# Gated linear attention, short convolution and squared-ReLU MLP layers with layer norms

A Trainium2 kernel in Tile, and a series of changes to it. Each change is traced through the code, then its result is given.

The kernel first runs a gated linear attention layer over 1,024 prompt tokens and 32 sample tokens, head by head, in three token groups, with fp32 products formed from high and low float32r parts. Then `mlp`, `conv` and `mlp` run as seven-product block multiplications (`UP`, `DOWN`) that move activations between the SBUF arrays `Z` and `Z2`. TensorE accumulates in PSUM, VectorE and ScalarE evacuate and normalise, and the sync and gpsimd queues load weights and store results. Deferred work is queued by `after` as chains of steps, and each chain's steps are emitted in order, by `tick` when they come due on `clock`, a running estimate of TensorE time, or by `need` at once. Tile pools with a fixed number of slots and tracked reads and writes order the engines once the code has been emitted.

## The inputs

The reference program's inputs, by name, type and shape:

~~~text
x_prompt: float32 [1, 1024, 1024]
x_sample: float32 [8, 4, 1024]
state_gla: float32 [1, 8, 4, 128, 256]
state_conv: float32 [1, 8, 2, 1024]
gla_w_in: float32 [1, 1024, 3088]
gla_w_gate_up: float32 [1, 16, 512]
gla_b_gate: float32 [1, 512]
gla_norm_g: float32 [1, 4, 256]
gla_w_o: float32 [1, 1024, 1024]
conv_w_in: float32 [1, 1024, 3072]
conv_w_conv: float32 [1, 3, 1024]
conv_w_out: float32 [1, 1024, 1024]
mlp_w_up: float32 [2, 1024, 4096]
mlp_w_down: float32 [2, 4096, 1024]
ln1_g: float32 [2, 1024]
ln1_b: float32 [2, 1024]
ln2_g: float32 [2, 1024]
ln2_b: float32 [2, 1024]
~~~

## The kernel

This version passes the check below. Parts that the changes do not touch are left out, as marked.

~~~python
import math
from contextlib import ExitStack
import concourse.bass as bass
import concourse.tile as tile
from concourse import mybir
from concourse.masks import make_identity
from concourse._compat import with_exitstack
F32 = mybir.dt.float32
F32R = mybir.dt.float32r
U8 = mybir.dt.uint8
AF = mybir.ActivationFunctionType
ALU = mybir.AluOpType
PSUM = bass.MemoryType.PSUM
P = 128
D = 1024
KC = D // P
SEQ = 1024
NSEQ = 8
LSEQ = 4
NS = NSEQ * LSEQ
NTOK = SEQ + NS
TGS = [(0, 384), (384, 384), (768, 288)]
TT = [(t * P, P) for t in range(8)] + [(SEQ, NS)]
H = 4
DK = 128
DV = 256
RANK = 16
CH = 64
TAU = 16.0
DFF = 4096
ALPHA = 4 ** 0.25
LN_EPS = 1e-5
RMS_EPS = 1e-6
RINGW = 392
NRING = 8
KB = 1
PE_GHZ = 2.24
WARM = 8
D_VAR, D_RSTD, D_FIN = 6000, 500, 1000
NW = 4
STEP = 800
NT = 264
TH = 2 * NT
NB = 8
AHEAD = 2
UP = (1, 2, 5, 6, 3, 7, 4)
DOWN = (7, 1, 6, 4, 2, 5, 3)
def f32(ap):
    return ap.bitcast(F32)
@with_exitstack
def hybrid_step(ctx, tc, x_prompt, x_sample, state_gla, state_conv, gla_w_in, gla_w_gate_up, gla_b_gate,
# ... lines 52 to 55 left out
    V, A, G, PE = nc.vector, nc.scalar, nc.gpsimd, nc.tensor
    count = [0]
    const = ctx.enter_context(tc.tile_pool(name="const", bufs=1))
    zp = ctx.enter_context(tc.tile_pool(name="zp", bufs=1))
    glac = ctx.enter_context(ExitStack())
    gx = glac.enter_context(tc.tile_pool(name="gx", bufs=1))
    psp = glac.enter_context(tc.tile_pool(name="psp", bufs=8, space=PSUM))
    rawp = glac.enter_context(tc.tile_pool(name="rawp", bufs=3))
    wp = glac.enter_context(tc.tile_pool(name="wp", bufs=NW))
    ringp = glac.enter_context(tc.tile_pool(name="ringp", bufs=NRING))
    small = glac.enter_context(tc.tile_pool(name="small", bufs=2))
    def nm(s):
        count[0] += 1
        return f"{s}{count[0]}"
    def ps():
        return psp.tile([P, 512], F32, tag="ps", name=nm("ps"))
    def ring():
        return ringp.tile([P, RINGW], F32, tag="ring", name=nm("ring"))
    def raw():
        return rawp.tile([P, D], F32, tag="raw", name=nm("raw"))
    ones_r = const.tile([P, P], F32R, name="ones_r")
    ident = const.tile([P, P], F32, name="ident")
    cbuf = const.tile([P, 288], F32, name="cbuf")
    make_identity(nc, ident)
    epst = {}
    for e in (LN_EPS, RMS_EPS):
        epst[e] = const.tile([P, 1], F32, name=f"eps{len(epst)}")
        V.memset(epst[e], e)
    ones_d = gx.tile([P, P], F32, name="ones_d")
    V.memset(ones_d, 1.0 / D)
    V.tensor_copy(ones_r, ones_d)
    XH = [gx.tile([P, KC, n], F32R, name=f"XH{i}") for i, (_, n) in enumerate(TGS)]
    XL = [gx.tile([P, KC, n], F32R, name=f"XL{i}") for i, (_, n) in enumerate(TGS)]
    zflat = zp.tile([P, KC * NTOK], F32, name="Z")
    Z = zflat.rearrange("p (k n) -> p k n", n=NTOK)
    ACC = [Z[:, :, t0:t0 + n] for t0, n in TGS]
    gconst = glac.enter_context(tc.tile_pool(name="gconst", bufs=1))
# ... lines 93 to 97 left out
    mask_p = gconst.tile([P, P], U8, name="mask_p")
# ... lines 99 to 102 left out
    blk = gconst.tile([NS, NSEQ], F32, name="blk")
    G.affine_select(blk, blk0, pattern=[[LSEQ, NSEQ]], compare_op=ALU.is_ge, fill=0.0, base=LSEQ - 1,
                    channel_multiplier=-1)
    mask_sf = ring()[:NS, :NS]
    V.tensor_tensor(mask_sf.rearrange("p (s l) -> p s l", l=LSEQ),
                    mask_f[:NS, :NS].rearrange("p (s l) -> p s l", l=LSEQ),
                    blk.unsqueeze(2).to_broadcast([NS, NSEQ, LSEQ]), op=ALU.mult)
    mask_s = gconst.tile([NS, NS], U8, name="mask_s")
    V.tensor_copy(mask_s, mask_sf)
    reset = gconst.tile([P, 384 + NS], mybir.dt.bfloat16, name="reset")
    V.memset(reset, 1.0)
    V.memset(reset[:, 0:384].rearrange("p (c t) -> p c t", t=CH)[:, :, 0:1], 0.0)
    V.memset(reset[:, 384:].rearrange("p (c t) -> p c t", t=LSEQ)[:, :, 0:1], 0.0)
    sT = [gconst.tile([P, P], F32, name=f"sT{i}") for i in range(2)]
    for s_ in sT:
        V.memset(s_, 0.0)
    sTs = gconst.tile([P, NS], F32, name="sTs")
    V.memset(sTs, 0.0)
    seq0, seq1 = (ring()[:, :8].rearrange("p (g j) -> p g j", j=2) for _ in range(2))
    G.affine_select(seq0, ones[:, :8].rearrange("p (g j) -> p g j", j=2), pattern=[[-36, 4], [-16, 2]],
                    compare_op=ALU.is_ge, fill=0.0, base=0, channel_multiplier=1)
    G.affine_select(seq1, seq0, pattern=[[36, 4], [16, 2]], compare_op=ALU.is_ge, fill=0.0, base=LSEQ - 1,
                    channel_multiplier=-1)
    seq = gconst.tile([P, 2], F32, name="seq")
    V.tensor_add(seq, seq1[:, 0, :], seq1[:, 1, :])
    for g in (2, 3):
        V.tensor_add(seq, seq, seq1[:, g, :])
    units = []
    w_in = gla_w_in[0]
    wi = w_in.rearrange("(k p) c -> p k c", p=P)
    def add(src, shape, centered=False):
        units.append((src, shape, centered))
    for h in range(H):
        for base in (0, 512):
            add(wi[:, :, base + h * DK:base + (h + 1) * DK], [KC, P])
        for half in range(2):
            add(wi[:, half * 4:half * 4 + 4, 1024 + h * DV:1024 + (h + 1) * DV], [4, DV])
        for m in range(2):
            c0 = 2048 + h * DV + m * P
            add(wi[:, :, c0:c0 + P], [KC, P])
        for m in range(2):
            r0 = h * DV + m * P
            add(gla_w_o[0, r0:r0 + P, :], [KC, P], True)
    ready = []
    issued = [0]
    def issue():
# ... lines 149 to 153 left out
        if len(src.shape) == 2:
            src = src.rearrange("p (a b) -> p a b", b=shape[1])
        nc.sync.dma_start(rv, src)
        hi = wp.tile([P, D], F32R, tag="whi", name=nm("whi"))
        lo = wp.tile([P, D], F32R, tag="wlo", name=nm("wlo"))
        if centered:
            mean = small.tile([P, 1], F32, tag="wmean", name=nm("wmean"))
# ... lines 161 to 169 left out
    def take():
        return ready.pop(0)
    clock = [0.0]
    later = []
    def cost(n, passes):
        clock[0] += passes * (n / PE_GHZ + 3.0)
    def after(key, *steps):
        later.append([clock[0] + steps[0][0], key, list(steps)])
    def run_one(chain):
        chain[2].pop(0)[1]()
        if chain[2]:
            chain[0] = clock[0] + chain[2][0][0]
        else:
            later.remove(chain)
    def tick():
        for chain in list(later):
            while chain[2] and chain[0] <= clock[0]:
                run_one(chain)
    def need(key):
        for chain in list(later):
            while chain[1] == key and chain[2]:
                run_one(chain)
    def mm(out, w, x, start=True, stop=True):
        PE.matmul(out, w, x, start=start, stop=stop)
        cost(out.shape[-1], 4)
    def mm3(out, wh, wl, xh, xl, first, last):
        PE.matmul(out, wh, xh, start=first, stop=False)
        PE.matmul(out, wh, xl, start=False, stop=False)
        PE.matmul(out, wl, xh, start=False, stop=last)
        cost(out.shape[-1], 3)
    def proj(unit, tg):
        wh, wl = unit
        n = TGS[tg][1]
        need(("x", tg))
        acc = ps()
        for k in range(KC):
            mm3(acc[:, :n], wh[:, k, :], wl[:, k, :], XH[tg][:, k, :], XL[tg][:, k, :], k == 0, k == KC - 1)
        tick()
        return acc
    def accumulate(us, hs, tg, first=False, last=None):
        n = TGS[tg][1]
        z = ACC[tg]
        while last is not None and tg in waiting:
            need(("centered", waiting[0]))
        sums = [None, None]
# ... lines 215 to 234 left out
    def explog():
        if table[0] != "explog":
            tc.keep_in_program_order(A.preload_act_table_set("natural_log_exp_and_others"))
            table[0] = "explog"
    def rstd_of(var_ps, n, eps, scale=1.0):
        v = ring()
        V.tensor_scalar(v[:, :n], var_ps[:, :n], scale, eps, op0=ALU.mult, op1=ALU.add)
# ... lines 242 to 250 left out
    def mean_over(src, n):
        hi = ringp.tile([P, RINGW], F32R, tag="ring", name=nm("ring"))
        lo = ringp.tile([P, RINGW], F32R, tag="ring", name=nm("ring"))
        V.tensor_copy(hi[:, :n], src[:, :n])
        V.tensor_sub(lo[:, :n], src[:, :n], f32(hi[:, :n]))
        def product():
            out = ps()
            PE.matmul(out[:, :n], ones_r, hi[:, :n], start=True, stop=False)
            PE.matmul(out[:, :n], ones_r, lo[:, :n], start=False, stop=True)
            cost(n, 2)
            return out
        return product
    def layer_norm(tg, sums, pg, pb):
# ... lines 264 to 266 left out
        if tg == 2:
            V.tensor_add(cbuf, sums[0][:, :n], sums[1][:, :n])
            return
        def split():
            V.tensor_add(sums[0][:, :n], sums[0][:, :n], sums[1][:, :n])
            box["mean"] = mean_over(sums[0], n)
        def var():
            box["var"] = box["mean"]()
        def rstd():
            box["rstd"] = rstd_of(box["var"], n, LN_EPS)
        def finish(k):
            pair = z[:, k:k + 2, :]
            V.tensor_tensor(pair, pair, box["rstd"][:, :n].unsqueeze(1).to_broadcast([P, 2, n]), op=ALU.mult)
            for i in (k, k + 1):
                A.activation(z[:, i, :], z[:, i, :], AF.Identity, scale=par[:, pg + i:pg + i + 1],
                             bias=par[:, pb + i:pb + i + 1])
        after(("x", tg), (1500, split), (D_VAR - 1500, var), (D_RSTD, rstd), *[(D_FIN, lambda k=k: finish(k)) for k in range(0, KC, 2)])
    waiting = []
    def center(tg):
        waiting.append(tg)
        if len(waiting) == 1:
            center_next()
    def center_next():
        tg = waiting[0]
        n = TGS[tg][1]
        z = ACC[tg]
        box = {}
        def total():
            need(("x", tg))
            s = box["s"] = small.tile([P, 384], F32, tag="s", bufs=1, name=nm("s"))
            G.tensor_add(s[:, :n], z[:, 0, :], z[:, 1, :])
            for k in range(2, KC):
                G.tensor_add(s[:, :n], s[:, :n], z[:, k, :])
        def split():
            box["mean"] = mean_over(box["s"], n)
        def mean():
            box["mu"] = box["mean"]()
        def less(k):
            pair = z[:, k:k + 2, :]
            V.tensor_tensor(pair, pair, box["mu"][:, :n].unsqueeze(1).to_broadcast([P, 2, n]), op=ALU.subtract)
        def done():
            waiting.pop(0)
            if waiting:
                center_next()
# ... lines 311 to 354 left out
    wg2 = ringp.tile([P, RINGW], F32R, tag="ring", name="wg2")[:, :KC * 2 * RANK].rearrange("p (k r) -> p k r", k=KC)
# ... lines 356 to 364 left out
    w_gate = gconst.tile([96, H * DK], F32R, name="w_gate")
# ... lines 366 to 377 left out
    par = const.tile([P, row], F32, name="par")
# ... lines 379 to 381 left out
    gl = [gconst.tile([96, n], F32R, name=f"gl{i}") for i, (_, n) in enumerate(TGS)]
    with tc.tile_pool(name="gp", bufs=3) as gp:
        def gt(tag, shape, bufs=3, dt=F32):
            return gp.tile(shape, dt, tag=tag, bufs=bufs, name=nm(tag))
        def segments(tg):
            return [(0, 384, CH)] if tg < 2 else [(0, 256, CH), (256, 288, LSEQ)]
# ... lines 388 to 459 left out
        def rms(h, tg, o):
            n = TGS[tg][1]
            box = {}
            def squares():
                box["a"], box["b"] = ring(), ring()
                A.activation(box["a"][:, :n], o[:, 0, :n], AF.Square)
                A.activation(box["b"][:, :n], o[:, 1, :n], AF.Square)
                (V if tg == 2 else G).tensor_add(box["a"][:, :n], box["a"][:, :n], box["b"][:, :n])
            def split():
                box["mean"] = mean_over(box["a"], n)
            def var():
                box["var"] = box["mean"]()
            def norm():
                rstd = rstd_of(box["var"], n, RMS_EPS, D // DV)
                for m in range(2):
                    ncol = col["norm_g"] + h * 2 + m
                    V.scalar_tensor_tensor(o[:, m, :n], o[:, m, :n], par[:, ncol:ncol + 1], rstd[:, :n],
                                           op0=ALU.mult, op1=ALU.mult)
            after(("rms", tg), (300, squares), (1500, split), (1500, var), (500, norm))
# ... lines 479 to 493 left out
        def core(h, qkk, uv, dec, o):
# ... lines 495 to 498 left out
            def early(t):
                tg, off, tn = t // 3, (t % 3) * P, TT[t][1]
                sl = slice(off, off + tn)
                q_, k_, kk_, qx = qkk[tg]
                pk2 = ps()
                if t < 8:
                    PE.transpose(pk2[:, :P], kk_[:, sl], ident)
                    k2t = [gt(f"k2{i}", [P, P], b, F32R) for i, b in (("h", 2), ("l", KB))]
                    V.tensor_copy(k2t[0], pk2[:, :P])
                    V.tensor_sub(k2t[1], pk2[:, :P], f32(k2t[0]))
                else:
                    kk4 = ring()[:, :P]
                    V.tensor_copy(kk4.rearrange("p (g t) -> p g t", g=4),
                                  kk_[:, sl].unsqueeze(1).to_broadcast([P, 4, NS]))
                    PE.transpose(pk2[:, :P], kk4, ident)
                    k2t = ring()[:, :2 * P]
                    for j in range(2):
                        V.tensor_scalar(k2t[:, j * P:(j + 1) * P], pk2[:, :P], seq[:, j:j + 1], None, op0=ALU.mult)
                psc = ps()
                mm(psc[:tn, :tn], k_[:, sl], q_[:, sl])
                if t < 8:
                    st = sT[t % 2]
                    V.copy_predicated(st, mask_p, psc[:, :P])
                    px = ps()
                    mm(px[:CH, :CH], k_[:, off:off + CH], qx[:, off + CH:off + P])
                    A.copy(st[0:CH, CH:P], px[:CH, :CH])
                else:
                    st = sTs
                    V.copy_predicated(st[:NS, :], mask_s, psc[:NS, :NS])
                return k2t, st
            def values(t):
                tg, off, tn = t // 3, (t % 3) * P, TT[t][1]
                sl = slice(off, off + tn)
                pv = ps()
                for k in range(KC):
                    wh, wl = uv[k // 4]
                    mm3(pv[:tn, :DV], XH[tg][:, k, sl], XL[tg][:, k, sl], wh[:, k % 4, :], wl[:, k % 4, :], k == 0,
                        k == KC - 1)
                vt = gt("vt", [P, DV], 2)
                if t == 8:
                    for g in range(4):
                        (V.tensor_copy, A.copy)[g % 2](vt[g * NS:(g + 1) * NS, :], pv[:NS, :DV])
                else:
                    A.copy(vt[:tn, :], pv[:tn, :DV])
                tick()
                return vt
            def chunks(t, k2t, st, vt):
                tg, off = t // 3, (t % 3) * P
                qx = qkk[tg][3]
                pkv = ps()
                vh, vl = gt("vh", [P, DV], 1, F32R), gt("vl", [P, DV], 1, F32R)
                G.tensor_copy(vh, vt)
                G.tensor_sub(vl, vt, f32(vh))
                mm3(pkv[:, :DV], k2t[0], k2t[1], vh, vl, True, True)
                S = state["S"]
                po = [ps(), ps()]
                for m in range(2):
                    mm(po[m][:, :P], vt[:, m * P:(m + 1) * P], st, stop=S is None)
                    if S is not None:
                        mm(po[m][:, :P], S[:, m * P:(m + 1) * P], qx[:, off:off + P], start=False)
                Sn = gt("S", [P, DV], 2)
                if S is None:
                    V.tensor_copy(Sn, pkv[:, :DV])
                else:
                    V.scalar_tensor_tensor(Sn, S, dec2[:, t:t + 1], pkv[:, :DV], op0=ALU.mult, op1=ALU.add)
                state["S"] = Sn
                for m in range(2):
                    A.copy(o[tg][:, m, off:off + P], po[m][:, :P])
            def sample(k2t, st, vt):
                tg, off = 2, 256
                q_ = qkk[tg][0]
                box = []
                def outputs():
                    po = ps()
                    for m in range(2):
                        ms = slice(m * P, (m + 1) * P)
                        mm(po[:, m * NS:(m + 1) * NS], vt[:, ms], st, stop=False)
                        for i in range(NSEQ):
                            c = i * LSEQ
                            mm(po[:, m * NS + c:m * NS + c + LSEQ], s0[i // 4][:, i % 4, ms],
                               q_[:, off + c:off + c + LSEQ], start=False, stop=i == NSEQ - 1)
                    A.copy(o[tg][:, :, off:off + NS], po[:, :2 * NS].rearrange("p (m t) -> p m t", t=NS))
                    rms(h, tg, o[tg])
                    after(("states",), (STEP, products), *[(STEP, lambda j=j: state(j)) for j in range(2)])
                def products():
                    box.extend(ps() for _ in range(4))
                    for j in range(2):
                        for g in range(4):
                            gs = slice(g * NS, (g + 1) * NS)
                            mm(box[g][:, j * DV:(j + 1) * DV], k2t[gs, j * P:(j + 1) * P], vt[gs, :])
                def state(j):
                    for g in range(4):
                        S = s0[j][:, g, :]
                        V.scalar_tensor_tensor(S, S, dec[:, 16 + 4 * j + g:17 + 4 * j + g],
                                               box[g][:, j * DV:(j + 1) * DV], op0=ALU.mult, op1=ALU.add)
                    nc.gpsimd.dma_start(gla_s[0, 4 * j:4 * j + 4, h].rearrange("s p v -> p s v"), s0[j])
                after(("sample",), (0, outputs))
            s0 = []
            e = early(0)
            vt = values(0)
            for t in range(9):
                if t == 5:
                    for half in range(2):
                        s0.append(raw().rearrange("p (s v) -> p s v", v=DV))
                        nc.gpsimd.dma_start(s0[half],
                                            state_gla[0, half * 4:half * 4 + 4, h].rearrange("s p v -> p s v"))
                if t < 8:
# ... lines 606 to 610 left out
                if t < 8:
                    chunks(t, *e, vt)
                    if t == 7:
                        nc.gpsimd.dma_start(gla_p[0, 0, h], state["S"])
                else:
                    sample(*e, vt)
                if t in (2, 5):
                    rms(h, t // 3, o[t // 3])
# ... lines 619 to 652 left out
            def out(tg, hs=hs, uo=uo, h=h, last=last):
                accumulate(uo, hs[tg], tg, first=h == 0, last=(col["ln1g"], col["ln1b"]) if last else None)
                if tg == 2:
                    issue()
                    issue()
# ... lines 658 to 679 left out
    def pool(name, **kw):
        return tc.tile_pool(name=name, bufs=1, reuse_waits="tile", **kw)
# ... lines 682 to 686 left out
    z2 = work.tile([P, KC * NTOK], F32, name="Z2")
    Z2 = z2.rearrange("p (k n) -> p k n", n=NTOK)
    SB = work.tile([P, NB, 512], F32, name="SB")
    cst = cbuf[:, 0:KC * 16].rearrange("p (j s) -> p j s", s=16)
    cnew = cbuf[:, KC * 16:KC * 34].rearrange("p (j s) -> p j s", s=18)
    HQ = {}
    def quads(p_, *qs):
        for q in qs:
            HQ[q] = [p_.tile([P, TH], F32, name=nm(f"H{q}_")) for s in range(NB)]
    quads(hp, 11, 22)
    quads(htop, 21, 12)
    def two(ap):
        return ap.rearrange("p (a b) -> p a b", b=NT)
    def ps2():
        return psq.tile([P, 1024], F32, tag="ps2", bufs=4, name=nm("pq"))
    def cols(ps_):
        return ps_.rearrange("p (a b) -> p a b", b=512)[:, :, 0:NT]
    def wt():
        return work.tile([P, 512], F32, tag="raw", bufs=6, name=nm("raw"))
    def tt():
        return work.tile([P, TH], F32, tag="tt", bufs=2, name=nm("tt"))
    def big():
        return work.tile([P, 4, TH], F32, tag="big", bufs=1, name=nm("big"))
    def split(src, n, tag, bufs, p_=work):
        p_ = p_[0] if isinstance(p_, list) else p_
        hi = p_.tile([P, n], F32R, tag=tag + "h", bufs=bufs, name=nm(tag + "h"))
        lo = p_.tile([P, n], F32R, tag=tag + "l", bufs=bufs, name=nm(tag + "l"))
        w = src.shape[-1]
        A.copy(hi[:, :w], src)
        V.tensor_sub(lo[:, :w], src, f32(hi[:, :w]))
        return hi, lo
    def load(queue, dst, src, **kw):
        if len(src.shape) == 3:
            dst = dst.rearrange("p (a b) -> p a b", b=src.shape[2])
        queue.dma_start(dst, src, **kw)
    def tq(t, i, j, k):
        return t[:, i * 4 + k, j * TH:(j + 1) * TH]
    def product(out, wh, wl, bh, bl, first, last, tiles=(0, 1), at=0):
        for i, (w, b) in enumerate(((wh, bh), (wh, bl), (wl, bh))):
            for n in tiles:
                c = at + n * 512
                PE.matmul(out[:, c:c + NT], w, b[:, n * NT:(n + 1) * NT], start=first and i == 0, stop=last and i == 2)
                cost(NT, 1)
    class Unit:
        def __init__(self, quad, plan, slot, *where):
            kind, self.blocks, self.leads = plan
            self.quad, self.slot, self.where = quad, slot, where or ("w", 3)
# ... lines 734 to 740 left out
        def ready(self):
            return self.behind is None or self.behind.parts is not None
# ... lines 743 to 754 left out
        def issue_all(self):
            while self.issued < len(self.blocks):
                self.issue()
        def split(self):
            self.issue_all()
            dst = SB[:, self.slot, :] if self.dst is None else self.dst
            self.parts = split(dst, 512, *self.where)
            return self.parts
    def last_tokens():
        n, z = TGS[2][1], ACC[2]
        room = big()
        v, y, t = (room.rearrange("p a b -> p (a b)")[:, i * n:(i + 1) * n] for i in range(3))
        box = {}
        def split_():
            box["parts"] = split(cbuf, TH, "b", 5)
        def var():
            box["var"] = ps2()[:, 0:n]
            for i, part in enumerate(box["parts"]):
                PE.matmul(box["var"], ones_r, part[:, 0:n], start=i == 0, stop=i == 1)
            cost(n, 2)
        def rstd_():
            V.tensor_scalar(v, box["var"], LN_EPS, None, op0=ALU.add)
            A.activation(y, box["var"], AF.Ln, bias=epst[LN_EPS])
            A.activation(y, y, AF.Exp, scale=-0.5)
            V.tensor_mul(t, y, y)
            V.scalar_tensor_tensor(t, t, -0.5, v, op0=ALU.mult, op1=ALU.mult)
            V.scalar_tensor_tensor(y, t, 1.5, y, op0=ALU.add, op1=ALU.mult)
        def finish(k):
            pair = z[:, k:k + 2, :]
            V.tensor_tensor(pair, pair, y.unsqueeze(1).to_broadcast([P, 2, n]), op=ALU.mult)
            for i in (k, k + 1):
                A.activation(z[:, i, :], z[:, i, :], AF.Identity, scale=par[:, col["ln1g"] + i:col["ln1g"] + i + 1],
                             bias=par[:, col["ln1b"] + i:col["ln1b"] + i + 1])
        after(("x", 2), (3000, split_), (3000, var), (3000, rstd_),
              *[(3000, lambda k=k: finish(k)) for k in range(0, KC, 2)])
    in_sb = {}
    ONE, TWO, SUM, ON1, ON2 = (11000,), (15000, 9000), (21000, 14000), (12000,), (17000, 9000)
    WUP = {1: ("raw", (11,), ONE), 2: ("raw", (12,), ONE), 5: ("sum", (21, 22), SUM), 6: ("on", (11,), ON1),
           3: ("on", (12,), ON1), 7: ("sum", (11, 21), SUM), 4: ("raw", (22,), ONE)}
    WDOWN = {7: ("raw", (11, 21), TWO), 1: ("raw", (11,), ONE), 6: ("raw", (11, "SB"), TWO), 4: ("raw", (22,), ONE),
             2: ("raw", (12,), ONE), 5: ("on", (), ()), 3: ("on", (11, 12), ON2)}
    EARLY = ("sum", (21, 22), SUM)
    steps = []
    def step(prep, work_, done, n=0, units=()):
        steps.append((prep, work_, done, n * 122, units))
    def hook(fn):
        step(None, None, fn)
    def up(x, pairs, relu):
        def blocks(prod, box):
            if prod == 1:
                return [split(tq(x, 0, 0, k), TH, "b", 5) for k in range(4)]
            if prod == 2:
                return [split(tq(x, 1, 0, k), TH, "b", 5) for k in range(4)]
            if prod == 3:
                return [split(tq(x, 1, 1, k), TH, "b", 5) for k in range(4)]
            out = []
            for k in range(4):
# ... lines 812 to 831 left out
            def final(h, sign):
                if relu:
                    A.activation(h, h, AF.Relu, scale=sign)
                    A.activation(h, h, AF.Square)
# ... lines 836 to 873 left out
                def work_(b2=b2):
                    acc = b2["acc"] = ps2()
                    wh, wl = b2["w"]
                    for k in range(4):
                        bh, bl = b2["b"][k]
                        product(acc, wh[:, k * P:(k + 1) * P], wl[:, k * P:(k + 1) * P], bh, bl, k == 0, k == 3)
# ... lines 880 to 883 left out
    def down(z, pairs, last, final=False):
        def block(prod, s, part=slice(0, TH)):
            h11, h12, h21, h22 = (HQ[q][s] for q in (11, 12, 21, 22))
            src = {7: h12, 1: h11, 6: h11, 4: h12, 2: h21, 5: h11, 3: h22}[prod]
# ... lines 888 to 924 left out
        def done_part(prod, j, n, acc):
            p = cols(acc)
            z12, z22 = (z[:, i * 4 + 2 * j:i * 4 + 2 * j + 2, TH + n * NT:TH + (n + 1) * NT] for i in range(2))
            V.tensor_add(z12, z12, p)
            if prod == 5:
                V.tensor_sub(z22, z22, p)
        box = {}
        n = len(pairs)
        groups = [[i] for i in range(n - 2)] + [[n - 2, n - 1]]
        def down_units(prod, g, *where):
            us = [Unit(pairs[i][1], WDOWN[prod], pairs[i][0], *where) for i in g]
            return us, [Unit(pairs[i][1], EARLY, pairs[i][0]) for i in g if prod == 1]
        for prod in DOWN[:5] if last else DOWN:
            accs = {}
            for g in groups:
                b2 = {}
                us, more = down_units(prod, g)
                def prep(prod=prod, g=g, b2=b2, us=us):
                    for i, u in zip(g, us):
                        b2[i] = u.split(), block(prod, pairs[i][0])
                def work_(g=g, b2=b2, accs=accs):
                    for m in range(4):
                        if 0 in g:
                            accs[m] = ps2()
                        for i in g:
                            (wh, wl), (bh, bl) = b2[i]
                            c = slice(m * P, (m + 1) * P)
                            product(accs[m], wh[:, c], wl[:, c], bh, bl, i == 0, i == n - 1)
                def finish(prod=prod, g=g, accs=accs):
                    if n - 1 in g:
                        for m in range(4):
                            done(prod, m, accs[m])
                step(prep, work_, finish, 24 * len(g), us + more)
            if prod in hooks:
                hook(hooks.pop(prod))
        if not last:
            return
        wbox = []
        for prod in DOWN[5:]:
            ws = {}
            for t in range(2):
                accs = {}
                for g in groups:
                    b2 = {}
                    us = down_units(prod, g, "r", NB, wbox)[0] if t == 0 else []
                    def prep(prod=prod, t=t, g=g, b2=b2, ws=ws, us=us):
                        if not wbox:
                            top.close()
                            wbox.append(top.enter_context(pool("wres")))
                        for i, u in zip(g, us):
                            ws[i] = u.split()
                        for i in g:
                            b2[i] = block(prod, pairs[i][0], slice(t * NT, (t + 1) * NT))
                    def work_(t=t, g=g, b2=b2, ws=ws, accs=accs):
                        for m in range(4):
                            if 0 in g and m % 2 == 0:
                                accs[m // 2] = ps2()
                            for i in g:
                                (wh, wl), (bh, bl) = ws[i], b2[i]
                                c = slice(m * P, (m + 1) * P)
                                product(accs[m // 2], wh[:, c], wl[:, c], bh, bl, i == 0, i == n - 1, (0,), m % 2 * 512)
                    def finish(prod=prod, t=t, g=g, accs=accs):
                        if n - 1 in g:
                            for j in range(2):
                                done_part(prod, j, t, accs[j])
# ... lines 990 to 992 left out
        def again():
            top.close()
            quads(top.enter_context(pool("htop")), 21, 12)
        if not final:
            hook(again)
    def rstd(pt, tn, p_):
        stats = p_.tile([P, 2, V.BN_STATS_DIM], F32, tag="stats", bufs=2, name=nm("stats"))
        for i in range(2):
            V.bn_stats(stats[:tn, i, :], pt[:tn, i * 512:i * 512 + 512])
        mv = p_.tile([P, V.BN_AGGR_DIM], F32, tag="mv", bufs=2, name=nm("mv"))
        V.bn_aggr(mv[:tn, :], stats[:tn, :, :])
        rs = p_.tile([P, 4], F32, tag="rs", bufs=2, name=nm("rs"))
# ... lines 1005 to 1012 left out
        return mv[:tn, 0:1], y, nb
    def turned(z, t0, tn):
        pt = ps2()
        for k in range(KC):
            PE.transpose(pt[:tn, k * P:(k + 1) * P], z[:, k, t0:t0 + tn], ident)
            cost(P, 2)
        return pt
    HT = [(t * P, min(P, TH - t * P)) for t in range(5)]
    ybox = {}
    def norm(z, th, tiles, pg, pb):
        def front(t, box):
            t0, tn = HT[t]
            if (th, t) == (0, 0):
                ybox.clear()
                ybox["y"] = big().rearrange("p a b -> p (a b)")
            ybox.get(t % 2, lambda: None)()
            ybox[t % 2] = lambda: back(t, box)
            yt = box["y"] = ybox["y"][:, t % 2 * D:(t % 2 + 1) * D]
            pt = turned(z, th * TH + t0, tn)
            _, r, nb = rstd(pt, tn, work)
            A.activation(yt[:tn, :], pt[:tn, :], AF.Identity, scale=r, bias=nb)
        def back(t, box):
            if box.pop("due", None) is None:
                return
            t0, tn = HT[t]
            pt = ps2()
            for k in range(KC):
                PE.transpose(pt[:, k * P:k * P + tn], box["y"][:tn, k * P:(k + 1) * P], ident[:tn, :tn])
                cost(tn, 2)
            for k in range(KC):
                o, i = z[:, k, th * TH + t0:th * TH + t0 + tn], pt[:, k * P:k * P + tn]
                g, b = par[:, pg + k:pg + k + 1], par[:, pb + k:pb + k + 1]
                if k % 2:
                    A.activation(o, i, AF.Identity, scale=g, bias=b)
                else:
                    V.tensor_scalar(o, i, g, b, op0=ALU.mult, op1=ALU.add)
        boxes = {t: {"due": True} for t in tiles}
        todo_ = []
        for i, t in enumerate(tiles):
            todo_.append((2000 if i else 300, lambda t=t: front(t, boxes[t])))
            if i:
                todo_.append((800, lambda t=tiles[i - 1]: back(t, boxes[t])))
        todo_.append((3000, lambda t=tiles[-1]: back(t, boxes[t])))
        after(("ln", th), *todo_)
    def norms(z, pg, pb):
        hooks[2] = lambda: norm(z, 0, (0, 1, 2, 3, 4), pg, pb)
        hooks[3, 0] = lambda: norm(z, 1, (0, 1), pg, pb)
        hooks[3, 1] = lambda: norm(z, 1, (2, 3, 4), pg, pb)
    def start_sum(z, x):
        for k in range(KC):
            A.mul(z[:, k, :], x[:, k, :], ALPHA)
    def mlp(layer, x, z):
        wu = mlp_w_up[layer].rearrange("(k p) c -> p k c", p=P)
        wd = mlp_w_down[layer]
        hooks[6] = lambda: start_sum(z, x)
        for b in range(2):
            pu, pd = [], []
            for s in range(NB):
                c = [(b * NB + s + 16 * i) * P for i in range(2)]
                def qu(ij, c=c):
                    i, j = ij // 10 - 1, ij % 10 - 1
                    return wu[:, j * 4:j * 4 + 4, c[i]:c[i] + P]
                def qd(ij, c=c):
                    i, j = ij // 10 - 1, ij % 10 - 1
                    return wd[c[j]:c[j] + P, i * 512:i * 512 + 512]
                pu.append((s, qu))
                pd.append((s, qd))
            up(x, pu, True)
            if b == 1:
                if layer == 0:
                    norms(z, col["ln2g"], col["ln2b"])
                else:
                    hooks[2] = ending
                    hooks[3, 0] = lambda: after(("end",), (500, lambda: rows_out(4)), (3500, lambda: rows_out(5)))
            down(z, pd, b == 1, layer == 1)
    def conv(x, z):
        cw = conv_w_in[0].rearrange("(k p) c -> p k c", p=P)
        base = {"b": 0, "c": D, "h": 2 * D}
        hooks[2] = states_in
        hooks[6] = lambda: start_sum(z, x)
        def taps(row, j, cg, hh, bg, sign):
            w = [par[:, col["conv"] + i * KC + j:col["conv"] + i * KC + j + 1] for i in range(3)]
            u = cg
            for t in range(2):
                V.tensor_mul(u[t], cg[t], hh[t])
                v = hh[t]
                A.activation(v, u[t], AF.Copy, scale=w[2])
            npr = SEQ - TH
            def add(o, i, k):
                V.scalar_tensor_tensor(o, i, w[k], o, op0=ALU.mult, op1=ALU.add)
            add(hh[0][:, 1:TH], u[0][:, 0:TH - 1], 1)
            add(hh[0][:, 2:TH], u[0][:, 0:TH - 2], 0)
            add(hh[1][:, 1:npr], u[1][:, 0:npr - 1], 1)
            add(hh[1][:, 2:npr], u[1][:, 0:npr - 2], 0)
            add(hh[1][:, 0:1], u[0][:, TH - 1:TH], 1)
            add(hh[1][:, 0:2], u[0][:, TH - 2:TH], 0)
            vs, us, st = (a.rearrange("p (s l) -> p s l", s=NSEQ) for a in (hh[1][:, npr:], u[1][:, npr:], cst[:, j, :]))
            add(vs[:, :, 1:4], us[:, :, 0:3], 1)
            add(vs[:, :, 2:4], us[:, :, 0:2], 0)
            add(vs[:, :, 0:1], st[:, :, 1:2], 1)
            add(vs[:, :, 0:2], st, 0)
            G.tensor_copy(cnew[:, j, 0:2], u[1][:, npr - 2:npr])
            G.tensor_copy(cnew[:, j, 2:].rearrange("p (s w) -> p s w", w=2), us[:, :, 2:4])
            for t in range(2):
                V.scalar_tensor_tensor(bg[t], hh[t], sign, bg[t], op0=ALU.mult, op1=ALU.mult)
        def quad_in(kind, j):
            def q(ij):
                i, k = ij // 10 - 1, ij % 10 - 1
                c = base[kind] + (j + 4 * i) * P
                return cw[:, k * 4:k * 4 + 4, c:c + P]
            return q
        def quad_out(j):
            def q(ij):
                i, k = ij // 10 - 1, ij % 10 - 1
                r = (j + 4 * k) * P
                return conv_w_out[0, r:r + P, i * 512:i * 512 + 512]
            return q
        for g in range(2):
            js = (2 * g, 2 * g + 1)
            gate = (4, 5) if g == 0 else (6, 7)
            pairs = [(gate[i], quad_in("b", j)) for i, j in enumerate(js)]
            pairs += [(i, quad_in("c", j)) for i, j in enumerate(js)]
            pairs += [(2 + i, quad_in("h", j)) for i, j in enumerate(js)]
            def rows(r, js=js, gate=gate):
                for i, j in enumerate(js):
                    q = ((11, 12), (21, 22))[r]
                    taps(r, j + 4 * r, *([HQ[a][s] for a in q] for s in (i, 2 + i, gate[i])), (1.0, -1.0)[r])
            hooks[3] = lambda rows=rows: rows(0)
            hooks[4] = lambda rows=rows: rows(1)
            up(x, pairs, False)
        hooks[1] = states
        norms(z, col["ln1g"] + KC, col["ln1b"] + KC)
        down(z, [(4 + j, quad_out(j)) for j in range(4)], True)
    def states_in():
        pc = ps2()
        for half in range(2):
            r = wt()
            hs = slice(half * 512, half * 512 + 512)
            nc.sync.dma_start(r[:2 * NSEQ, :], state_conv[0].rearrange("s w d -> (s w) d")[:, hs])
            for j in range(4):
                c = (half * 4 + j) * 16
                PE.transpose(pc[:, c:c + 16], r[:16, j * P:(j + 1) * P], ident[:16, :16])
        V.tensor_copy(cst, pc[:, :KC * 16].rearrange("p (j s) -> p j s", s=16))
    def states():
        for half in range(2):
            pc, cout = ps2(), wt()
            for j in range(4):
                PE.transpose(pc[:18, j * P:(j + 1) * P], cnew[:, half * 4 + j, :], ident)
            A.copy(cout[:18, :], pc[:18, 0:512])
            hs = slice(half * 512, half * 512 + 512)
            nc.gpsimd.dma_start(conv_p[0, 0][:, hs], cout[0:2, :])
            nc.gpsimd.dma_start(conv_s[0].rearrange("s w d -> (s w) d")[:, hs], cout[2:18, :])
    end = [zflat[:, i * D:(i + 1) * D] for i in range(6)]
    def ending():
        for i, src in enumerate((ln2_g, ln2_b)):
            nc.gpsimd.dma_start(end[i], src[1:2, :].to_broadcast([P, D]))
        after(("end",), *[(4000, lambda t=t: rows_out(t)) for t in range(4)])
    def rows_out(t):
        t0, tn = TT[t]
        pt = turned(Z2, t0, tn)
        mean, r, _ = rstd(pt, tn, work)
        yt = end[2 + t % 4]
        out = y_prompt[0, t0:t0 + tn, :] if t < 8 else y_sample.rearrange("s l d -> (s l) d")
        for i in range(2):
            cs = slice(i * 512, i * 512 + 512)
            V.scalar_tensor_tensor(yt[:tn, cs], pt[:tn, cs], mean, end[0][:tn, cs], op0=ALU.subtract, op1=ALU.mult)
            if t >= 6:
                V.scalar_tensor_tensor(yt[:tn, cs], yt[:tn, cs], r, end[1][:tn, cs], op0=ALU.mult, op1=ALU.add)
                nc.sync.dma_start(out[:, cs], yt[:tn, cs])
        if t < 6:
            A.mul(yt[:tn, :], yt[:tn, :], r)
            nc.gpsimd.dma_start(yt[:tn, :], end[1][:tn, :], accum_op=ALU.add)
            nc.sync.dma_start(out, yt[:tn, :])
    last_tokens()
    mlp(0, Z, Z2)
    conv(Z2, Z)
    mlp(1, Z, Z2)
    todo = [prep for prep, *_ in steps if prep is not None]
    at, dmas = 0, []
    for *_, ns, units in steps:
        for u in units:
            dmas += [(at - lead, u) for lead in u.leads]
        at += ns
    dmas.sort(key=lambda d: d[0])
    n_ready = n_run = at = 0
    with tc.manual_schedule(engines={nc.sync.engine, nc.gpsimd.engine}):
        for _, work_, done, ns, _ in steps:
            if work_ is not None:
                while n_ready < min(len(todo), n_run + 1 + AHEAD):
                    todo[n_ready]()
                    n_ready += 1
                for d in [d for d in dmas if d[0] <= at + ns and d[1].ready()]:
                    dmas.remove(d)
                    if d[1].issued < len(d[1].blocks):
# ... lines 1207 to 1215 left out
_INS = ['x_prompt', 'x_sample', 'state_gla', 'state_conv', 'gla_w_in', 'gla_w_gate_up', 'gla_b_gate', 'gla_norm_g',
        'gla_w_o', 'conv_w_in', 'conv_w_conv', 'conv_w_out', 'mlp_w_up', 'mlp_w_down', 'ln1_g', 'ln1_b', 'ln2_g',
        'ln2_b']
_OUTS = [((1, 1024, 1024), 'float32'), ((8, 4, 1024), 'float32'), ((1, 1, 4, 128, 256), 'float32'),
         ((1, 8, 4, 128, 256), 'float32'), ((1, 1, 2, 1024), 'float32'), ((1, 8, 2, 1024), 'float32')]
def kernel(**inputs):
# ... lines 1222 to 1226 left out
    for name in _INS:
        a = _np.ascontiguousarray(inputs[name])
        arrays[f"in_{name}"] = a
        args.append(nc.dram_tensor(f"in_{name}", a.shape, mybir.dt.from_np(a.dtype), kind="ExternalInput").ap())
    for i, (shape, dtype) in enumerate(_OUTS):
        dt = mybir.dt.from_np(_np.dtype(dtype))
        args.append(nc.dram_tensor(f"out_{i}", shape, dt, kind="ExternalOutput").ap())
# ... lines 1234 to 1238 left out
~~~

## The check

Each version is built for the chip and then run in the instruction-level simulator with its race detector on. The run must end, and the outputs must be finite and agree with the reference within bounds. A version can fail by a data race (a PSUM bank conflict among them), a semaphore race, a deadlock, NaN or inf, wrong values, a read of memory that it has not written, or a refusal by the build. The simulator fills memory that was never written with NaN and refuses most reads of bytes that still belong to an earlier tile. Tile gives a tile its slot at its first write; tiles of one tag take their slots in the order in which the code first writes them, while other ready work may be reordered; a deadlock over slots is found when the kernel is built.

## Change 1, to the kernel above

~~~diff
--- before.py
+++ after.py
@@ -1039,20 +1039,20 @@
             for k in range(KC):
                 PE.transpose(pt[:, k * P:k * P + tn], box["y"][:tn, k * P:(k + 1) * P], ident[:tn, :tn])
                 cost(tn, 2)
-            for k in range(KC):
-                o, i = z[:, k, th * TH + t0:th * TH + t0 + tn], pt[:, k * P:k * P + tn]
-                g, b = par[:, pg + k:pg + k + 1], par[:, pb + k:pb + k + 1]
-                if k % 2:
-                    A.activation(o, i, AF.Identity, scale=g, bias=b)
-                else:
-                    V.tensor_scalar(o, i, g, b, op0=ALU.mult, op1=ALU.add)
+            pv = pt.rearrange("p (k t) -> p k t", t=P)
+            c = th * TH + t0
+            A.copy(z[:, :, c:c + tn], pv[:, :, 0:tn])
+            if t == 4:
+                for k in range(KC):
+                    zk = z[:, k, th * TH:(th + 1) * TH]
+                    V.tensor_scalar(zk, zk, par[:, pg + k:pg + k + 1], par[:, pb + k:pb + k + 1], op0=ALU.mult,
+                                    op1=ALU.add)
         boxes = {t: {"due": True} for t in tiles}
-        todo_ = []
-        for i, t in enumerate(tiles):
-            todo_.append((2000 if i else 300, lambda t=t: front(t, boxes[t])))
-            if i:
-                todo_.append((800, lambda t=tiles[i - 1]: back(t, boxes[t])))
-        todo_.append((3000, lambda t=tiles[-1]: back(t, boxes[t])))
+        todo_ = [(300, lambda: front(tiles[0], boxes[tiles[0]]))]
+        for a, b in zip(tiles, (*tiles[1:], None)):
+            if b is not None:
+                todo_.append((3200 if a == tiles[0] else 400, lambda b=b: front(b, boxes[b])))
+            todo_.append((2800, lambda a=a: back(a, boxes[a])))
         after(("ln", th), *todo_)
     def norms(z, pg, pb):
         hooks[2] = lambda: norm(z, 0, (0, 1, 2, 3, 4), pg, pb)
~~~

The second half of `norm` now copies each transposed tile into `z` with one `A.copy`, applies the scale and shift per half when `t == 4`, and runs each tile's `front` before the previous tile's `back`. Two things are to be checked: whether every other tile of half `th` is in `z` before `back` for tile 4 scales that half, and whether each `front` overwrites only a half of `ybox["y"]` already read.

For half 0, `todo_` is one list that `run_one` pops in order, with `back` of tile 4 last. For half 1, tiles 0, 1 and tiles 2, 3, 4 are two lists, but fronts 2 and 3 call `ybox.get(t % 2, lambda: None)()`, which runs the backs of tiles 0 and 1 if still due.

The same call can run half 0's tile 4 from half 1. In `mlp(0, Z, Z2)` half 0 ends after 26,100 of `clock`, and half 1 is queued at 34,800. In `conv` half 1 is queued at 17,400, when half 0 has reached front 3, because chains move only between steps. Half 1's front 0 then runs tile 2's back; only front 2, queued a pass later, could reach tile 4, and before that `need(("ln", 0))` of the next `up` runs the rest of half 0's list in order. Every tile is copied before the scaling.

`yt` is one of two 1,024-column halves, chosen by `t % 2`. That call emits the transposes that read a half before the activation that rewrites it, and `box.pop("due", None)` stops a second run. Only halves already read are overwritten.

Verdict: it passes the check.

Result: the version passed the check.

## Change 2, on top of change 1

~~~diff
--- before.py
+++ after.py
@@ -127,6 +127,10 @@
     V.tensor_add(seq, seq1[:, 0, :], seq1[:, 1, :])
     for g in (2, 3):
         V.tensor_add(seq, seq, seq1[:, g, :])
+    rep4 = gconst.tile([P, NS], F32, name="rep4")
+    V.tensor_add(rep4, ident[:, 0:NS], ident[:, NS:2 * NS])
+    for g in (2, 3):
+        V.tensor_add(rep4, rep4, ident[:, g * NS:(g + 1) * NS])
     units = []
     w_in = gla_w_in[0]
     wi = w_in.rearrange("(k p) c -> p k c", p=P)
@@ -278,9 +282,13 @@
             pair = z[:, k:k + 2, :]
             V.tensor_tensor(pair, pair, box["rstd"][:, :n].unsqueeze(1).to_broadcast([P, 2, n]), op=ALU.mult)
             for i in (k, k + 1):
-                A.activation(z[:, i, :], z[:, i, :], AF.Identity, scale=par[:, pg + i:pg + i + 1],
-                             bias=par[:, pb + i:pb + i + 1])
-        after(("x", tg), (1500, split), (D_VAR - 1500, var), (D_RSTD, rstd), *[(D_FIN, lambda k=k: finish(k)) for k in range(0, KC, 2)])
+                g, b = par[:, pg + i:pg + i + 1], par[:, pb + i:pb + i + 1]
+                if i == k:
+                    A.activation(z[:, i, :], z[:, i, :], AF.Identity, scale=g, bias=b)
+                else:
+                    V.tensor_scalar(z[:, i, :], z[:, i, :], g, b, op0=ALU.mult, op1=ALU.add)
+        d_var, d_rstd, d_fin = (1500, 100, 100) if tg else (D_VAR - 1500, D_RSTD, D_FIN)
+        after(("x", tg), (1500, split), (d_var, var), (d_rstd, rstd), *[(d_fin, lambda k=k: finish(k)) for k in range(0, KC, 2)])
     waiting = []
     def center(tg):
         waiting.append(tg)
@@ -568,15 +576,24 @@
                 tg, off = 2, 256
                 q_ = qkk[tg][0]
                 box = []
+                def inter():
+                    pi = ps()
+                    for j in range(2):
+                        for g in range(4):
+                            PE.matmul(pi[g * NS:(g + 1) * NS, j * DV:(j + 1) * DV], q_[:, off:off + NS], s0[j][:, g, :],
+                                      start=True, stop=True)
+                    cost(DV, 8)
+                    x = ring()[:, :DV]
+                    V.tensor_scalar(x, pi[:, 0:DV], seq[:, 0:1], None, op0=ALU.mult)
+                    V.scalar_tensor_tensor(x, pi[:, DV:2 * DV], seq[:, 1:2], x, op0=ALU.mult, op1=ALU.add)
+                    box.append(x)
                 def outputs():
+                    x = box.pop()
                     po = ps()
                     for m in range(2):
                         ms = slice(m * P, (m + 1) * P)
                         mm(po[:, m * NS:(m + 1) * NS], vt[:, ms], st, stop=False)
-                        for i in range(NSEQ):
-                            c = i * LSEQ
-                            mm(po[:, m * NS + c:m * NS + c + LSEQ], s0[i // 4][:, i % 4, ms],
-                               q_[:, off + c:off + c + LSEQ], start=False, stop=i == NSEQ - 1)
+                        mm(po[:, m * NS:(m + 1) * NS], x[:, ms], rep4, start=False)
                     A.copy(o[tg][:, :, off:off + NS], po[:, :2 * NS].rearrange("p (m t) -> p m t", t=NS))
                     rms(h, tg, o[tg])
                     after(("states",), (STEP, products), *[(STEP, lambda j=j: state(j)) for j in range(2)])
@@ -592,7 +609,7 @@
                         V.scalar_tensor_tensor(S, S, dec[:, 16 + 4 * j + g:17 + 4 * j + g],
                                                box[g][:, j * DV:(j + 1) * DV], op0=ALU.mult, op1=ALU.add)
                     nc.gpsimd.dma_start(gla_s[0, 4 * j:4 * j + 4, h].rearrange("s p v -> p s v"), s0[j])
-                after(("sample",), (0, outputs))
+                after(("sample",), (0, inter), (2000, outputs))
             s0 = []
             e = early(0)
             vt = values(0)
@@ -794,6 +811,7 @@
     WDOWN = {7: ("raw", (11, 21), TWO), 1: ("raw", (11,), ONE), 6: ("raw", (11, "SB"), TWO), 4: ("raw", (22,), ONE),
              2: ("raw", (12,), ONE), 5: ("on", (), ()), 3: ("on", (11, 12), ON2)}
     EARLY = ("sum", (21, 22), SUM)
+    ALL = ("sum", (11, 12, 21, 22), (40000, 32000, 24000, 16000))
     steps = []
     def step(prep, work_, done, n=0, units=()):
         steps.append((prep, work_, done, n * 122, units))
@@ -932,7 +950,10 @@
         n = len(pairs)
         groups = [[i] for i in range(n - 2)] + [[n - 2, n - 1]]
         def down_units(prod, g, *where):
-            us = [Unit(pairs[i][1], WDOWN[prod], pairs[i][0], *where) for i in g]
+            if prod == 3 and n == 4:
+                us = [Unit(pairs[i][1], ALL, i, *where) for i in g]
+            else:
+                us = [Unit(pairs[i][1], WDOWN[prod], pairs[i][0], *where) for i in g]
             return us, [Unit(pairs[i][1], EARLY, pairs[i][0]) for i in g if prod == 1]
         for prod in DOWN[:5] if last else DOWN:
             accs = {}
@@ -1166,7 +1187,12 @@
     def ending():
         for i, src in enumerate((ln2_g, ln2_b)):
             nc.gpsimd.dma_start(end[i], src[1:2, :].to_broadcast([P, D]))
-        after(("end",), *[(4000, lambda t=t: rows_out(t)) for t in range(4)])
+        rows_later((0, 1, 2, 3), 6000)
+    def rows_later(tiles, each):
+        for i, t in enumerate(tiles):
+            box = []
+            after(("end",), (500 + i * each, lambda t=t, box=box: box.extend(rows_out(t))),
+                  (9000, lambda box=box: box[0]()), (9000, lambda box=box: box[1]()))
     def rows_out(t):
         t0, tn = TT[t]
         pt = turned(Z2, t0, tn)
@@ -1181,8 +1207,8 @@
                 nc.sync.dma_start(out[:, cs], yt[:tn, cs])
         if t < 6:
             A.mul(yt[:tn, :], yt[:tn, :], r)
-            nc.gpsimd.dma_start(yt[:tn, :], end[1][:tn, :], accum_op=ALU.add)
-            nc.sync.dma_start(out, yt[:tn, :])
+        return (lambda: nc.gpsimd.dma_start(yt[:tn, :], end[1][:tn, :], accum_op=ALU.add),
+                lambda: nc.sync.dma_start(out, yt[:tn, :]))
     last_tokens()
     mlp(0, Z, Z2)
     conv(Z2, Z)
~~~

The change batches the sample state products through `inter` and `rep4`, adds the `ALL` weight plan, retimes `layer_norm`, and makes `rows_out` return its last two DMAs as functions, run by `rows_later`. Two things are to be checked: whether every `rows_out(t)` with `t < 6` has both returned functions called, and whether `x` times `rep4` gives each sample token only its own sequence's state product.

`rows_out` issues no DMA itself for `t < 6`: it ends with `A.mul` and returns two functions. `rows_later` keeps them in `box` and calls `box[0]()` and `box[1]()`, and `ending` uses it for tiles 0 to 3. The other printed caller is still `hooks[3, 0] = lambda: after(("end",), (500, lambda: rows_out(4)), (3500, lambda: rows_out(5)))`. `run_one` executes `chain[2].pop(0)[1]()` and drops the value. Both pairs of functions are lost: `end[2]` and `end[3]` receive scaled rows, but the addition of `end[1]` and the store to `out` are never issued.

`seq[p, j]` is 1 where p is 32g + t and token t belongs to sequence 4j + g, so `x` keeps a token's product only in the block of its own sequence. `rep4[p, t]` is 1 where p mod 32 is t, so the matmul adds four blocks, three of them zero. This place holds.

`TT[4]` and `TT[5]` are rows 512 to 767 of `y_prompt`. With their stores missing, that part of the output stays unwritten memory, which the simulator fills with NaN.

Verdict: it produces NaN or inf.

Result: the version produced NaN or inf.

~~~text
output 0 (1, 1024, 1024): relative error nan (under 2e-2 is asked for); farthest at (0, 512, 0): nan for 1.9298292398452759; 262144 of 1048576 elements are not finite
output 1 (8, 4, 1024): relative error 4.134e-06 (under 2e-2 is asked for); farthest at (4, 2, 70): 0.7694774270057678 for 0.7693861126899719
output 2 (1, 1, 4, 128, 256): relative error 2.470e-06 (under 2e-2 is asked for); farthest at (0, 0, 2, 22, 97): -16.386882781982422 for -16.386959075927734
output 3 (1, 8, 4, 128, 256): relative error 8.955e-07 (under 2e-2 is asked for); farthest at (0, 6, 3, 42, 171): -5.243636131286621 for -5.243679046630859
output 4 (1, 1, 2, 1024): relative error 6.766e-06 (under 2e-2 is asked for); farthest at (0, 0, 1, 101): -101.51859283447266 for -101.51806640625
[cut]
~~~

## Change 3, to the kernel above

~~~diff
--- before.py
+++ after.py
@@ -1166,7 +1166,12 @@
     def ending():
         for i, src in enumerate((ln2_g, ln2_b)):
             nc.gpsimd.dma_start(end[i], src[1:2, :].to_broadcast([P, D]))
-        after(("end",), *[(4000, lambda t=t: rows_out(t)) for t in range(4)])
+        rows_later((0, 1, 2, 3), 6000)
+    def rows_later(tiles, each):
+        for i, t in enumerate(tiles):
+            box = []
+            after(("end",), (500 + i * each, lambda t=t, box=box: box.extend(rows_out(t))),
+                  (9000, lambda box=box: box[0]()), (9000, lambda box=box: box[1]()))
     def rows_out(t):
         t0, tn = TT[t]
         pt = turned(Z2, t0, tn)
@@ -1181,8 +1186,8 @@
                 nc.sync.dma_start(out[:, cs], yt[:tn, cs])
         if t < 6:
             A.mul(yt[:tn, :], yt[:tn, :], r)
-            nc.gpsimd.dma_start(yt[:tn, :], end[1][:tn, :], accum_op=ALU.add)
-            nc.sync.dma_start(out, yt[:tn, :])
+        return (lambda: nc.gpsimd.dma_start(yt[:tn, :], end[1][:tn, :], accum_op=ALU.add),
+                lambda: nc.sync.dma_start(out, yt[:tn, :]))
     last_tokens()
     mlp(0, Z, Z2)
     conv(Z2, Z)
~~~

`rows_out` now returns its accumulating DMA and its output DMA as two functions instead of issuing them for `t < 6`, and `ending` schedules tiles 0 to 3 through the new `rows_later`. Two things are to be checked: whether every caller of `rows_out` with `t < 6` runs both returned functions, and whether each `end` buffer's deferred DMAs are issued before a later `rows_out` rewrites that buffer.

Two printed places call `rows_out` with `t < 6`. `ending` goes through `rows_later`, whose first step does `box.extend(rows_out(t))` and whose next two call `box[0]()` and `box[1]()`; that serves tiles 0 to 3. In `mlp`, the line `hooks[3, 0] = lambda: after(("end",), (500, lambda: rows_out(4)), (3500, lambda: rows_out(5)))` is unchanged. Its steps are run by `chain[2].pop(0)[1]()`, which ignores what they return. For tiles 4 and 5 the row is normalised and multiplied into `yt`, and then neither the accumulating DMA nor `nc.sync.dma_start(out, yt[:tn, :])` is ever issued.

Tiles 4 and 5 rewrite `end[2]` and `end[3]`, last used by tiles 0 and 1. Those two chains issue their stores 18,500 and 24,500 of `clock` after `ending`, plus at most 8,700 for waiting on step ends, while `hooks[3, 0]` comes 288 matmuls, 34,800, after it. These rewrites come late enough.

`TT[4]` and `TT[5]` start at rows 512 and 640, so rows 512 to 767 of `y_prompt` get no store. The simulator holds NaN in memory that was never written, and the output is not finite there.

Verdict: it produces NaN or inf.

Result: the version produced NaN or inf.

~~~text
output 0 (1, 1024, 1024): relative error nan (under 2e-2 is asked for); farthest at (0, 512, 0): nan for 1.9298292398452759; 262144 of 1048576 elements are not finite
output 1 (8, 4, 1024): relative error 4.140e-06 (under 2e-2 is asked for); farthest at (4, 2, 70): 0.7694797515869141 for 0.7693861126899719
output 2 (1, 1, 4, 128, 256): relative error 2.470e-06 (under 2e-2 is asked for); farthest at (0, 0, 2, 22, 97): -16.386882781982422 for -16.386959075927734
output 3 (1, 8, 4, 128, 256): relative error 8.955e-07 (under 2e-2 is asked for); farthest at (0, 6, 3, 42, 171): -5.243636131286621 for -5.243679046630859
output 4 (1, 1, 2, 1024): relative error 6.746e-06 (under 2e-2 is asked for); farthest at (0, 0, 1, 101): -101.51861572265625 for -101.51806640625
[cut]
~~~
